# A change to a kernel

A Trainium2 kernel in Tile. Each change is traced through the code before it is run; then its result is given, and at the end why.

## The inputs

From the reference program:

~~~python
D_MODEL = 1024
BATCH = 1
SEQ = 512
DEPTH = 1
SC_WIDTH = D_MODEL // 4
SC_GROUPS = 4
SC_KERNEL = 3
SB_HEAD_DIM = 64
SB_HEADS = (D_MODEL // 4) // SB_HEAD_DIM
SB_WIDTH = SB_HEADS * SB_HEAD_DIM
SB_BLOCK = 128
SSM_INNER = D_MODEL // 2
SSM_HEAD_DIM = 64
SSM_HEADS = SSM_INNER // SSM_HEAD_DIM
SSM_GROUPS = 2
SSM_STATE = 64
SSM_CONV = 4
SSM_CHUNK = 256
SSM_CONV_DIM = SSM_INNER + 2 * SSM_GROUPS * SSM_STATE
N_BRANCH = 3
FFN_HIDDEN = -(-8 * D_MODEL // (3 * 256)) * 256
NORM_EPS = 1e-6
N_MOD = 6
PROJ_SIZES = (SC_WIDTH, SC_WIDTH, SC_WIDTH,
              SB_WIDTH, SB_WIDTH, SB_WIDTH,
              SSM_INNER, SSM_CONV_DIM, SSM_HEADS,
              D_MODEL, D_MODEL, D_MODEL)
IN_PROJ = sum(PROJ_SIZES)
kernel_name = "hybrid_shortconv_stickbreak_ssd_block"
_drawn_inputs = setup_inputs
def setup_inputs(seed: int = 0) -> dict:
    key = jax.random.key(seed)
    ks = jax.random.split(key, 24)
    f32 = jnp.float32
    def nrm(k, shape, fan_in):
        return jax.random.normal(k, shape, f32) * (fan_in ** -0.5)
    def gain(k, shape):
        return 1.0 + 0.05 * jax.random.normal(k, shape, f32)
    dt0 = jnp.exp(jax.random.uniform(ks[14], (DEPTH, SSM_HEADS), f32,
                                     jnp.log(1e-3), jnp.log(1e-1)))
    return {
        "x": jax.random.normal(ks[0], (BATCH, SEQ, D_MODEL), f32),
        "c": jax.random.normal(ks[1], (BATCH, D_MODEL), f32),
        "mod_w": nrm(ks[2], (DEPTH, D_MODEL, N_MOD * D_MODEL), D_MODEL),
        "mod_b": 0.02 * jax.random.normal(ks[3], (DEPTH, N_MOD * D_MODEL), f32),
        "g_pre_mix": gain(ks[4], (DEPTH, D_MODEL)),
        "g_post_mix": gain(ks[5], (DEPTH, D_MODEL)),
        "g_pre_ffn": gain(ks[6], (DEPTH, D_MODEL)),
        "g_post_ffn": gain(ks[7], (DEPTH, D_MODEL)),
        "w_in": nrm(ks[8], (DEPTH, D_MODEL, IN_PROJ), D_MODEL),
        "sc_conv_w": nrm(ks[9], (DEPTH, SC_KERNEL, SC_WIDTH), SC_KERNEL),
        "ssm_conv_w": nrm(ks[10], (DEPTH, SSM_CONV, SSM_CONV_DIM), SSM_CONV),
        "ssm_conv_b": 0.02 * jax.random.normal(ks[11], (DEPTH, SSM_CONV_DIM), f32),
        "ssm_dt_bias": dt0 + jnp.log(-jnp.expm1(-dt0)),
        "ssm_a_log": jnp.log(jax.random.uniform(ks[12], (DEPTH, SSM_HEADS), f32, 1.0, 16.0)),
        "ssm_d": 1.0 + 0.1 * jax.random.normal(ks[13], (DEPTH, SSM_HEADS), f32),
        "ssm_norm_w": gain(ks[15], (DEPTH, SSM_INNER)),
        "w_sc_out": nrm(ks[16], (DEPTH, SC_WIDTH, D_MODEL), SC_WIDTH),
        "w_sb_out": nrm(ks[17], (DEPTH, SB_WIDTH, D_MODEL), SB_WIDTH),
        "w_ssm_out": nrm(ks[18], (DEPTH, SSM_INNER, D_MODEL), SSM_INNER),
        "w_o": nrm(ks[19], (DEPTH, D_MODEL, D_MODEL), D_MODEL),
        "w_ffn_in": nrm(ks[20], (DEPTH, D_MODEL, 2 * FFN_HIDDEN), D_MODEL),
        "w_ffn_out": nrm(ks[21], (DEPTH, FFN_HIDDEN, D_MODEL), FFN_HIDDEN),
    }
def setup_inputs(seed=0):
    import zlib
    import numpy as np
    out = dict(_drawn_inputs(seed))
    spreads = {}
    factors = {'ssm_conv_b': 8.0, 'ssm_d': 8.0, 'ssm_norm_w': 5.535}
    for name, (base, spread) in spreads.items():
        noise = np.random.default_rng([zlib.crc32(name.encode()), seed]).standard_normal(out[name].shape)
        drawn = base * np.exp(spread * noise) if base else spread * noise
        out[name] = __import__('jax').numpy.asarray(drawn.astype(out[name].dtype))
    for name, factor in factors.items():
        out[name] = (out[name] * factor).astype(out[name].dtype)
    return out
~~~

## The kernel

This version passes the check below. Parts that the changes do not touch are left out, as marked.

~~~python
from contextlib import ExitStack, nullcontext
import concourse.bass as bass
import concourse.tile as tile
from concourse import mybir
from concourse._compat import with_exitstack
F32 = mybir.dt.float32
FR = mybir.dt.float32r
AF = mybir.ActivationFunctionType
ALU = mybir.AluOpType
PSUM = bass.MemoryType.PSUM
P = 128
T = 512
NTB = T // P
D = 1024
KD = D // P
# ... lines 16 to 26 left out
def hybrid_block(ctx: ExitStack, tc, x, c, mod_w, mod_b, g_pre_mix, g_post_mix, g_pre_ffn,
# ... lines 28 to 31 left out
    vec, act, pool, pe = nc.vector, nc.scalar, nc.gpsimd, nc.tensor
# ... lines 33 to 36 left out
    cp = ctx.enter_context(tc.tile_pool(name="cp", bufs=1))
    wp = ctx.enter_context(tc.tile_pool(name="wp", bufs=4))
    sm = ctx.enter_context(tc.tile_pool(name="sm", bufs=2))
    gp = ctx.enter_context(tc.tile_pool(name="gp", bufs=1))
    ps = ctx.enter_context(tc.tile_pool(name="ps", bufs=8, space=PSUM))
    def bank(name):
        return ps.tile([P, 512], F32, tag="bank", name=name)
    def half(hf):
        return slice(hf * 512, hf * 512 + 512)
    def blk(tb):
        return slice(tb * P, (tb + 1) * P)
    act.preload_act_table_set("natural_log_exp_and_others")
    hh = gp.tile([P, KD, T], FR, tag="h_hi", name="hh")
    hl = gp.tile([P, KD, T], FR, tag="h_lo", name="hl")
    tq = ctx.enter_context(tc.tile_pool(name="tq", bufs=1, side="right"))
    def q2(name, dt=F32):
        return tq.tile([P, 512], dt, tag="q2", name=name, bufs=12)
    ma = ExitStack()
    tp = ma.enter_context(tc.tile_pool(name="tp", bufs=1))
    def t2(name, dt=F32):
        return tp.tile([P, 512], dt, tag="t2", name=name, bufs=NT2)
    c8 = cp.tile([P, KD], F32, name="c8")
    nc.scalar.dma_start(c8, c[0].rearrange("(p r) -> p r", r=KD))
    def raw_tile():
        return wp.tile([P, 2048], F32, tag="wraw", name="wraw", bufs=3)
# ... lines 62 to 70 left out
    def load_wx(k):
        wr = [t2("wxr")[:, 0:256], t2("wxr")[:, 0:384]]
# ... lines 73 to 76 left out
    xn = [[t2("xn") for _ in range(2)] for _ in range(NTB)]
    wrs = {}
    for tb in range(NTB):
        for hf in range(2):
            nc.sync.dma_start(xn[tb][hf], x[blk(tb), half(hf)])
# ... lines 82 to 92 left out
    def load_rows(eng, parts):
        for r0, src in parts:
            s2 = src.rearrange("a (r q) -> (a r) q", q=P)
            r0 = r0 + 32 if r0 >= 32 else r0
            eng.dma_start(rows[r0:r0 + s2.shape[0], :], s2)
# ... lines 98 to 104 left out
    pool.affine_select(out=ident, in_=ident, compare_op=ALU.not_equal, fill=1.0, base=0,
                       pattern=[[-1, P]], channel_multiplier=1)
    ones = cp.tile([P, P], F32, name="ones")
    pool.memset(ones, 1.0)
    onesr = cp.tile([P, P], FR, name="onesr")
    pool.memset(onesr.bitcast(F32), 1.0)
    dtb = cp.tile([P, 8], F32, name="dtb")
    aneg = cp.tile([P, 8], F32, name="aneg")
    dsk = cp.tile([P, 8], F32, name="dsk")
    def load_late():
        load_rows(nc.gpsimd, late)
        nc.gpsimd.dma_start(dtb, ssm_dt_bias[0].partition_broadcast(P))
        nc.gpsimd.dma_start(aneg, ssm_a_log[0].partition_broadcast(P))
        nc.gpsimd.dma_start(dsk, ssm_d[0].partition_broadcast(P))
# ... lines 119 to 127 stand in the diff
        pe.matmul(o, wlo, xhi, start=False, stop=stop)
    def sigm(dst, src):
        act.activation(dst, src, AF.Exp, scale=-1.0)
        act.activation(dst, dst, AF.Ln, bias=one_c)
        act.activation(dst, dst, AF.Exp, scale=-1.0)
    chunks, pieces, raws = [], [], []
    at = {"dma": 0, "split": 0, "use": 0, "raw": 0}
    def w_cols(src, c0, n=256):
        chunks.append(("cols", [[(0, KD, src[:, c0:c0 + n])]], n, n // P))
    def w_rows(src, k0, nk, fs, ncol):
        chunks.append(("rows", [[(0, nk, src[k0 * P:(k0 + nk) * P, fs])]], ncol,
                       nk * ncol // 1024))
    def load_chunk():
        kind, groups, ncol, npc = chunks[at["dma"]]
        at["dma"] += 1
        if kind == "wino":
            pieces.extend((kind, None, None, g) for g in groups)
            return
        got = []
        for parts in groups:
            raw = raw_tile()[:, 0:KD * 256 if kind != "cols" else KD * ncol]
            raw = raw.rearrange("p (k n) -> p k n", n=ncol)
            for k0, nk, src in parts:
                src = src if kind == "mod" else src.rearrange("(k p) n -> p k n", k=nk)
                nc.sync.dma_start(raw[:, k0:k0 + nk, :], src)
            got.append(raw)
        if kind == "mod":
            raws.append(got[0])
# ... lines 156 to 167 stand in the diff
        nk = {"cols": KD, "v": 2, "rows": 1024 // n}[kind]
        hi = wp.tile([P, 1024], FR, tag="whi", name="whi")[:, 0:nk * n]
        lo = wp.tile([P, 1024], FR, tag="wlo", name="wlo")[:, 0:nk * n]
        hi = hi.rearrange("p (k n) -> p k n", n=n)
        lo = lo.rearrange("p (k n) -> p k n", n=n)
        ks = slice(j * nk, (j + 1) * nk)
        if kind == "cols":
            split(hi, lo, raw[:, :, blk(j)])
        else:
            split(hi[:, :, 0:ncol], lo[:, :, 0:ncol], raw[:, ks, :])
        if kind == "v":
            split(hi[:, :, 256:264], lo[:, :, 256:264], wdr[:, ks, :])
        pieces[at["split"]] = (hi, lo)
        at["split"] += 1
    def split_to(n):
        while at["split"] < min(n, n_pieces):
            with tc.high_priority() if at["split"] < 5 else nullcontext():
                split_piece()
    def piece():
        i = at["use"]
        at["use"] += 1
# ... lines 189 to 200 stand in the diff
    def wino_src(u, i, g):
        c0 = g * FFN + (2 * u + i) * P
        return w_ffn_in[:, c0:c0 + P].rearrange("(k p) n -> p k n", k=8)
    def wino_load(u, i):
        if i and u in (1, 2):
            units[u][i] = []
            for a in range(2):
                raw = late_pool["fp"].tile([P, 2, T], F32, tag="f4", name="rawf", bufs=NU)
                for g in range(2):
                    nc.sync.dma_start(raw[:, g].rearrange("p (k n) -> p k n", k=4),
                                      wino_src(u, i, g)[:, 4 * a:4 * a + 4])
                units[u][i].append(raw)
            return
        if i and u % 2 or (u, i) == (0, 1):
            raw = late_pool["fp"].tile([P, 2048], F32, tag="raw4", name="wraw", bufs=1)
        else:
            raw = raw_tile()
        raw = raw.rearrange("p (g k n) -> p g k n", g=2, k=8)
        for g in range(2):
# ... lines 220 to 248 stand in the diff
        at["raw"] += 1
        while len(raws) <= i:
            load_chunk()
        return raws[i]
    V = cp.tile([P, 72], F32, name="V")
    b1p = cp.tile([P, KD], F32, name="b1p")
    sc8 = cp.tile([P, KD], F32, name="sc8")
    ss = sm.tile([P, NTB, 2], F32, name="ss1", bufs=1)
    rs = sm.tile([P, NTB], F32, name="rs1", bufs=1)
    px = {}
    def start_pre(k):
        mw2 = mws.pop(k).rearrange("p r j n -> p r (j n)")
        acc = t2("smacc").rearrange("p (a n) -> p a n", a=2)
        for r in range(2):
            act.activation(acc[:, r, :], mw2[:, r], AF.Copy, scale=sc8[:, r:r + 1])
        return mw2, acc
    def start_mod(k, pre=None):
        mw2, acc = pre or start_pre(k)
        for r in range(2, KD):
            vec.scalar_tensor_tensor(acc[:, r % 2, :], mw2[:, r], sc8[:, r:r + 1],
                                     acc[:, r % 2, :], op0=ALU.mult, op1=ALU.add)
        out_ = sm.tile([P, 256], F32, tag="macc", name="macc")
        vec.tensor_tensor(out_, acc[:, 0, :], acc[:, 1, :], ALU.add)
        return out_
    def start_col(k, acc):
# ... lines 274 to 277 left out
        vec.tensor_scalar(col[:, 0:1], pm[:, 0:1], V[:, R_MODB + k:R_MODB + k + 1], None,
                          op0=ALU.add)
        vec.tensor_scalar(col[:, 1:2], pm[:, 1:2], b1p[:, k:k + 1],
                          V[:, R_GMIX + k:R_GMIX + k + 1], op0=ALU.add, op1=ALU.mult)
# ... lines 282 to 287 left out
    def start_lo(k, h32, ts):
        vec.tensor_tensor(hl[:, k, ts], h32[:, ts], hh[:, k, ts].bitcast(F32), ALU.subtract)
    def start_w(k):
        wr = wrs.pop(k)
        wh = wp.tile([P, NX * P], FR, tag="whi", name="wxh")
        wl = wp.tile([P, NX * P], FR, tag="wlo", name="wxl")
        for r_, cs in zip(wr, (slice(0, 256), slice(256, 640))):
            act.copy(wh[:, cs], r_)
            pool.tensor_tensor(wl[:, cs], r_, wh[:, cs].bitcast(F32), ALU.subtract)
# ... lines 297 to 304 left out
    def squares(tb, eng2):
        act.activation(t2("sqx"), xn[tb][0], AF.Square, accum_out=ss[:, tb, 0:1])
        if eng2 is act:
            act.activation(t2("sqx"), xn[tb][1], AF.Square, accum_out=ss[:, tb, 1:2])
        else:
            vec.scalar_tensor_tensor(t2("sqx"), xn[tb][1], 1.0, xn[tb][1], op0=ALU.mult,
                                     op1=ALU.mult, accum_out=ss[:, tb, 1:2])
    def x_scale(t0):
        tr = slice(t0, t0 + 2)
        vec.tensor_tensor(rs[:, tr], ss[:, tr, 0], ss[:, tr, 1], ALU.add)
        rstd_from(rs[:, tr], rs[:, tr], D)
        for tb in (t0, t0 + 1):
# ... lines 317 to 319 left out
    with tc.manual_schedule(engines={ET.PE, ET.DVE, ET.Activation, ET.Pool}):
        act.activation(sc8, c8, AF.Exp, scale=-1.0)
        vec.tensor_scalar(sc8, sc8, 1.0, None, op0=ALU.add)
# ... lines 323 to 331 left out
        h32 = t2("h32")
        vec.tensor_copy(V[:, 0:24], pv[:, 0:24])
        vec.tensor_scalar(b1p, V[:, R_MODB + 8:R_MODB + 16], 1.0, None, op0=ALU.add)
# ... lines 335 to 357 left out
        for k in range(KD):
# ... lines 359 to 376 left out
            if more:
# ... lines 378 to 380 left out
                h32 = t2("h32")
# ... lines 382 to 408 left out
    tmpt = t2("tmpt")
# ... lines 410 to 414 left out
    for q in range(2):
        s_ = t2("sel32")
        s4 = s_.rearrange("p (h t) -> p h t", h=4)
# ... lines 418 to 425 left out
    def ssm_conv(m, src):
        xp = tp.tile([P, T + 3], F32, tag="xp", name="xp", bufs=2)
        pool.memset(xp[:, 0:3], 0.0)
        act.copy(xp[:, 3:], src)
        cv = t2("cv")
        def wcol(k):
            return V[:, R_SSM + 6 * k + m:R_SSM + 6 * k + m + 1]
        vec.tensor_scalar(cv, xp[:, 3:], wcol(3), V[:, R_CB + m:R_CB + m + 1], op0=ALU.mult,
                          op1=ALU.add)
        for k in (2, 1, 0):
            vec.scalar_tensor_tensor(cv, xp[:, k:k + T], wcol(k), cv, op0=ALU.mult, op1=ALU.add)
        sigm(xs[m], cv)
# ... lines 438 to 443 left out
    def w_mod(part, hf, rh):
        n0 = part * D + hf * 512
        src = mod_w[:, n0:n0 + 512].rearrange("(p r) n -> p r n", r=KD)
        chunks.append(("mod", [[(0, 4, src[:, 4 * rh:4 * rh + 4, :])]], 512, 0))
    def w_proj(mp):
        cs = slice(mp * 256, (mp + 1) * 256)
        chunks.append(("cols", [[(0, 2, w_sc_out[:, cs]), (2, 2, w_sb_out[:, cs]),
# ... lines 451 to 453 left out
    chunks.append(("v", [[(0, KD, w_in[:, C_V:C_V + 256])]], 256, 4))
# ... lines 455 to 467 left out
    for _ in range(2):
# ... lines 469 to 471 left out
    for hf in range(2):
        for k0 in range(0, MF, 4):
# ... lines 474 to 486 left out
        for tb in range(NTB):
# ... lines 488 to 490 left out
    for tb in range(NTB):
# ... lines 492 to 501 left out
    vec.tensor_scalar(r_, e_, 2.0, None, op0=ALU.add)
# ... lines 503 to 510 left out
    vec.scalar_tensor_tensor(pl, pl, 1.0, r_, op0=ALU.add, op1=ALU.mult)
    vec.tensor_scalar(dt, dt, 0.0, None, op0=ALU.max)
    vec.scalar_tensor_tensor(dt, pl, 2.0, dt, op0=ALU.mult, op1=ALU.add)
# ... lines 514 to 538 left out
    def attention():
# ... lines 540 to 547 left out
        def first(pr, cb, heads, st):
            n = T - cb * P
            w = max(n, 256)
            pz = bank("pz")
            for j, h in enumerate(heads):
                for q_ in (qhi, qlo):
                    pe.matmul(pz[:, j * w:(j + 1) * w], khl[h][:, blk(cb)], q_[h][:, T - w:],
                              start=(j == 0 and q_ is qhi), stop=False, skip_group_check=True)
            zv = view(pz, cb, w)[:, :, w - n:]
            et = t2("sb_e")
            ev = view(et, cb, n)
            with tc.high_priority():
                act.activation(ev, zv, AF.Abs)
                act.activation(ev, ev, AF.Exp, scale=-1.0)
                act.activation(ev, ev, AF.Ln, bias=one_c)
                vec.scalar_tensor_tensor(ev, zv, 0.0, ev, op0=ALU.max, op1=ALU.add)
                causal(ev)
                def parts():
                    sh, sl = view(t2("sb_hi", FR), cb, n), view(t2("sb_lo", FR), cb, n)
                    vec.tensor_copy(sh, ev)
                    vec.tensor_tensor(sl, ev, sh.bitcast(F32), ALU.subtract)
                    return sh, sl
                mine = parts()
            after = [st.get((cb + 1, h)) for h in heads]
            if cb == 3:
                for j, h in enumerate(heads):
                    st[cb, h] = (ev[:, j:j + 1], mine[0], mine[1], ev)
            elif cb:
                if cb == 2:
                    pool.tensor_tensor(ev[:, :, P:], ev[:, :, P:], after[0][3], ALU.add)
                else:
                    pool.tensor_tensor(ev[:, :, P:], ev[:, :, P:], after[0][0], ALU.add)
                sums = parts()
                for j, h in enumerate(heads):
                    st[cb, h] = (ev[:, j:j + 1], sums[0], sums[1], ev)
            return zv, mine, after
# ... lines 584 to 600 left out
        def third(pr, cb, heads, av_):
            avs = [av_[:, e, :] for e in range(av_.shape[1])]
            if len(heads) < 2:
                if heads[0] % 2 == 0:
                    held.append(avs[0])
                    return
                avs.insert(0, held.pop())
            if cb == 3:
                po[pr] = bank("po")
            for e in range(2):
                pe.matmul(po[pr][own[e], cb * P:], vblk(cb, 2 * pr + e), avs[e],
                          start=(cb == 3), stop=(cb == 0), skip_group_check=True)
            if cb == 0:
                act.copy(ybh[pr], po[pr])
                vec.tensor_tensor(ybl[pr], po[pr], ybh[pr].bitcast(F32), ALU.subtract)
        po, held, two, three = {}, [], None, None
        units = []
        for pr in range(2):
            a, b, st = 2 * pr, 2 * pr + 1, {}
            units += [(pr, 3, (a, b), st), (pr, 2, (a, b), st), (pr, 1, (a,), st),
                      (pr, 1, (b,), st), (pr, 0, (a,), st), (pr, 0, (b,), st)]
        for u in units + [None, None]:
            nxt = u and u[:3] + first(*u)
# ... lines 624 to 626 left out
            two = nxt
# ... lines 628 to 634 left out
    def ssd():
# ... lines 636 to 650 left out
        for tb in (1, 3):
# ... lines 652 to 654 left out
        for tb in range(NTB):
# ... lines 656 to 662 left out
            if tb % 2:
                yield
        ptb = bank("ptb")
        for tb in range(2):
            pe.transpose(ptb[:, tb * P:(tb + 1) * P], xs[4][:, tb * P:(tb + 1) * P], ident)
        btok = tp.tile([P, 2, P], F32, name="btok", bufs=1)
        act.copy(btok, ptb[:, 0:256].rearrange("p (a n) -> p a n", a=2))
        pr = bank("pr")
        for tb in range(NTB):
            pe.transpose(pr[0:8, tb * P:(tb + 1) * P], acs[:, tb, :], ident)
        acr = t2("acr", FR)
        pool.memset(acr.bitcast(F32), 0.0)
        vec.tensor_copy(acr[0:8, :], pr[0:8, :])
        vec.tensor_tensor(acr[32:40, :], pr[0:8, :], acr[0:8, :].bitcast(F32), ALU.subtract)
        wend = sm.tile([P, 2, 8], F32, name="wend")
        vec.tensor_tensor(wend, acs[:, 4:5, :].to_broadcast([P, 2, 8]), acs[:, 0:2, :],
                          ALU.subtract)
        act.activation(wend, wend, AF.Exp)
        xend = []
        for tb in range(2):
            xe = t2("xend")
            vec.tensor_tensor(v8(xe), xdt[tb],
                              wend[:, tb, :].unsqueeze(2).to_broadcast([P, 8, 64]), ALU.mult)
            xend.append(xe)
        yield
        cbm = []
        for g in range(2):
            bz = bzs[g]
            for ch in range(2):
                m_ = q2("cbm")
# ... lines 693 to 698 left out
                act.copy(m_[:, 0:384], pcb[:, 0:384])
# ... lines 700 to 703 left out
                cbm.append(m_)
        yield
# ... lines 706 to 710 left out
        prev = t2("prev")
        pool.memset(prev, 0.0)
        for g in range(2):
            gs = slice(g * 64, (g + 1) * 64)
            act.copy(prev[gs, g * 256:(g + 1) * 256], pst[gs, 0:256])
        prev = v8(prev)
        yield
        def decays(h):
# ... lines 719 to 721 left out
            ce = t2("ce")
            act.activation(ce[:, 0:256], pb[:, 256:512], AF.Exp)
            decs = []
            for ch in range(2):
                dec = t2("dec")
                for j in range(2):
                    tb = 2 * ch + j
                    n = 256 - j * P
                    vec.tensor_scalar(dec[:, j * 256:j * 256 + n], pb[:, tb * P:tb * P + n],
                                      acs[:, tb, h:h + 1], 0.0, op0=ALU.subtract, op1=ALU.min)
# ... lines 732 to 734 left out
                decs.append(dec)
            vec.tensor_tensor(ce[:, 0:256], ce[:, 0:256], xs[5][:, 256:512], ALU.mult)
            return decs, ce
        def apply(m, two):
            py = bank("py")
            for ch in range(2):
                for j in range(2):
                    tb = 2 * ch + j
                    n = 256 - j * P
                    for e, (decs, ce) in enumerate(two):
# ... lines 745 to 747 left out
            for e, (decs, ce) in enumerate(two):
                pe.matmul(py[own[e], 256:512], prev[:, 2 * m + e, :], ce[:, 0:256], start=False,
                          stop=True, skip_group_check=True)
            y = t2("ys")
            vec.scalar_tensor_tensor(y, xs[m], dcol[:, m:m + 1], py, op0=ALU.mult, op1=ALU.add)
            ys.append(y)
        queue = []
        for h in range(8):
            queue.append(decays(h))
            yield
            if len(queue) > 2:
                apply(h // 2 - 1, (queue.pop(0), queue.pop(0)))
        apply(3, queue)
        yield
        while len(zs) < 4:
            yield
        for g in range(2):
            sq = [t2("sqy") for _ in range(2)]
# ... lines 766 to 769 left out
            pool.tensor_tensor(sq[0], sq[0], sq[1], ALU.add)
            sh, sl = t2("sqh", FR), t2("sql", FR)
            split(sh, sl, sq[0])
            yield
# ... lines 774 to 776 left out
            rg = t2("rg")
            rstd_from(rg, pg, 256)
            for j in range(2):
# ... lines 780 to 782 left out
                split(ych[m], ycl[m], ys[m])
        yield
# ... lines 785 to 790 left out
    yah = [q2("yah", FR) for _ in range(2)]
    yal = [q2("yal", FR) for _ in range(2)]
    cvs = []
    for m in range(2):
        p1 = bank("pscc")
        cm_tile(p1, piece())
        cc = t2("cc")
        act.copy(cc, p1)
        cvs.append(cc)
    pump()
    for m in range(2):
# ... lines 802 to 804 left out
        up = tp.tile([P, T + 3], F32, tag="xp", name="up", bufs=2)
# ... lines 806 to 811 left out
        for k in (1, 0):
            vec.scalar_tensor_tensor(cv, up[:, k:k + T], wcol(k), cv, op0=ALU.mult, op1=ALU.add)
    for m in range(2):
# ... lines 815 to 818 left out
        split(yah[m], yal[m], cvs[m])
    for m in range(4):
        pz = bank("pzz")
        cm_tile(pz, piece())
        sg = t2("sgz")
        sigm(sg, pz)
        vec.tensor_tensor(sg, sg, pz, ALU.mult)
        zs.append(sg)
        pump()
    def gate():
# ... lines 829 to 831 left out
        gt = t2("gate")
        sigm(gt, pgt)
        return gt
    gts = [gate() for _ in range(6)]
    G1 = [t2("G1") for _ in range(2)]
    SH, SC = [], []
    rows_of = {2: (G1, g_post_mix, 0.0), 3: (SH, None, 0.0), 4: (SC, g_pre_ffn, 1.0)}
    def mods_in_turn(steps, rest, parts_):
        def row(part, hf, am):
            dsts, gain, plus = rows_of[part]
            dst = dsts[hf]
# ... lines 843 to 845 left out
            if gain is None:
                act.copy(dst, pm)
            else:
                vec.scalar_tensor_tensor(dst, pm, plus, dst, op0=ALU.add, op1=ALU.mult)
        last = None
        for part, hf in steps:
            if hf == 0 and part in (3, 4):
                rows_of[part][0].extend(q2("SHSC") for _ in range(2))
# ... lines 854 to 857 left out
                                    gain[0, hf * 512:hf * 512 + 512].partition_broadcast(P))
            acc = sm.tile([P, 512], F32, tag="macc2", name="macc2", bufs=1)
            for rh in range(2):
                mw = mod_chunk()
                for r in range(4):
                    c_ = sc8[:, 4 * rh + r:4 * rh + r + 1]
                    if rh + r == 0:
                        act.activation(acc, mw[:, r], AF.Copy, scale=c_)
                    else:
                        vec.scalar_tensor_tensor(acc, mw[:, r], c_, acc, op0=ALU.mult,
                                                 op1=ALU.add)
                if rh == 0:
                    yield
                    if last is not None:
# ... lines 872 to 877 stand in the diff
            if rest:
                yield
        yield
        row(*last)
    mh, ml, merged = [], [], []
    def split_merged():
        mh.append(t2("mh", FR))
        ml.append(t2("ml", FR))
        split(mh[-1], ml[-1], merged.pop(0))
    sides.append(mods_in_turn([(p_, hf) for p_ in (2, 3, 4) for hf in range(2)], True,
                              lambda: (t2("mah", FR), t2("mah", FR))))
    for mp in range(4):
        nxt = []
        if mp < 3:
            nxt = [gate() for _ in range(6)]
        else:
            while sides:
                pump()
        for j in range(2):
            m = 2 * mp + j
            hi, lo = piece()
            acc = None
            for b, (k0, nk, bh, bl) in enumerate(((0, 2, yah, yal), (2, 2, ybh, ybl),
                                                  (4, 4, ych, ycl))):
                pb = bank("pbr")
                for k in range(nk):
                    mm3(pb, hi[:, k0 + k, :], lo[:, k0 + k, :], bh[k], bl[k], k == 0,
# ... lines 905 to 909 left out
                elif m < 7:
                    nc.gpsimd.dma_start(acc, gt, accum_op=ALU.add)
                else:
                    vec.tensor_tensor(acc, acc, gt, ALU.add)
            if merged:
                split_merged()
            merged.append(acc)
            if m == 7:
                split_merged()
        gts = nxt
    hbh = gp.tile([P, 4, 4, 256], FR, tag="h_hi", name="hbh")
    hbl = gp.tile([P, 4, 4, 256], FR, tag="h_lo", name="hbl")
    x1 = gp.tile([P, NTB, D], F32, tag="x16", name="x1")
    for tb in range(NTB):
        nc.gpsimd.dma_start(x1[:, tb, :], x[blk(tb), :])
    def wo_mm(pos, tb, w, k):
        for hf in range(2):
            mm3(pos[hf], mh[k][:, blk(tb)], ml[k][:, blk(tb)], w[0][:, 0, half(hf)],
                w[1][:, 0, half(hf)], k == 0, k == KD - 1)
    sts, xms = {}, {}
    def chain_sq(tb, pos):
        st = sts[tb] = sm.tile([P, 6], F32, tag="st", name="st", bufs=4)
        for hf in range(2):
            act.activation(t2("sq2"), pos[hf], AF.Square, accum_out=st[:, hf:hf + 1])
    def chain_norm(tb, pos):
        st = sts[tb]
        vec.tensor_tensor(st[:, 0:1], st[:, 0:1], st[:, 1:2], ALU.add)
# ... lines 937 to 951 stand in the diff
        rstd_from(st[:, 5:6], st[:, 3:4], D)
    def chain_h2(tb):
        for hf in range(2):
            vec.scalar_tensor_tensor(xms[tb][hf], xms[tb][hf], sts[tb][:, 5:6], SH[hf],
                                     op0=ALU.mult, op1=ALU.add)
    def h2_tr(tb):
        pts = []
        for q in range(2):
            pt = bank("pt2")
            for j in range(4):
                pe.transpose(pt[:, blk(j)], xms[tb][q][:, blk(j)], ident)
            pts.append(pt.rearrange("p (k t) -> p k t", k=4))
        return pts
    raws2 = {}
    def h2_tiles(tb):
        for q, p3 in enumerate(h2_tr(tb)):
            split(hbh[:, q, :, blk(tb)], hbl[:, q, :, blk(tb)], p3)
            raws2[q, tb] = q2("braw").rearrange("p (k t) -> p k t", k=4)
            act.copy(raws2[q, tb], p3)
    def late_mm(tb):
        for k in range(KD - LATE, KD):
            wo_mm(pos[tb], tb, ws[k], k)
    todo = []
    for tp2 in range(2):
        tbs = (2 * tp2, 2 * tp2 + 1)
        pos = {tb: [bank("pwo") for _ in range(2)] for tb in tbs}
        ws = {}
        for k in range(KD - LATE):
            ws[k] = piece()
            for tb in tbs:
                wo_mm(pos[tb], tb, ws[k], k)
            if todo and k >= 2:
                h2_tiles(todo.pop(0))
        for k in range(KD - LATE, KD):
            ws[k] = piece()
        if tp2:
            break
        for tb in tbs:
            late_mm(tb)
# ... lines 991 to 996 stand in the diff
    def f4_tile(name, dt=F32):
        return fp.tile([P, 2, T], dt, tag="f4", name=name, bufs=NU)
    def temp(tag, n, bufs=1):
        return fx.tile([P, n], F32, tag=tag, name=tag, bufs=bufs)
    lo_t, hi_t = slice(0, 256), slice(256, 512)
    tb_of = {1: 0, 2: 1, 3: 2, 5: 3}
# ... lines 1003 to 1010 stand in the diff
        at["use"] += 1
        split_to(i + ahead)
        hi, lo = pieces[wino0 + WINO.index((u, q))]
        flush()
        for g in range(2):
            cs = slice(g * 256, g * 256 + 256)
            for k in range(4):
                if q in tb_of:
                    xh, xl = hbh[:, tb_of[q], k, :], hbl[:, tb_of[q], k, :]
                else:
                    xh, xl = (t_[k // 2][:, k % 2, :] for t_ in tx[q])
                for part, (a_, b_) in enumerate(((hi, xh), (hi, xl), (lo, xh))):
                    pe.matmul(o[:, cs], a_[:, g, k, :], b_,
# ... lines 1024 to 1037 stand in the diff
        c2 = two(temp("c2", 1024))
        vec.tensor_tensor(c2[:, 0, :], p7, u2, ALU.add)
# ... lines 1040 to 1049 stand in the diff
        fls.append([lo[:, m, :] for m in range(2)])
    def f_split(u):
        if u < 4:
            for parts_ in (fhs, fls):
                parts_.append([q2("fparts", FR) for _ in range(2)])
            for m in range(2):
                split(fhs[u][m], fls[u][m], f4s[u][:, m, :])
        else:
            f_parts(u, *[fo.tile([P, 2, T], FR, tag="f4o", name="fparts", bufs=4) if u < 6
                         else f4_tile("fparts", FR) for _ in range(2)])
    f4s, fhs, fls, pts = [], [], [], {}
# ... lines 1061 to 1200 stand in the diff
    def mah_late():
        t_ = wp.tile([P, 1024], FR, tag="whi", name="mah")
        return t_[:, 0:512], t_[:, 512:1024]
    so = sm.tile([P, NTB, 4], F32, name="so", bufs=1)
    y0 = gp.tile([P, NTB, 512], F32, tag="h_hi", name="y0")
    tt = gp.tile([P, 8, 512], F32, tag="h_lo", name="tt")
    G2 = [tt[:, 0, :], tt[:, 1, :]]
    rows_of[5] = (G2, g_post_ffn, 0.0)
    def fo_mm(o, tb, w, k0, cs):
        for k in range(2):
            mm3(o[:, cs], fhs[k0 // 2][k][:, blk(tb)], fls[k0 // 2][k][:, blk(tb)],
                w[0][:, k, cs], w[1][:, k, cs], k0 + k == 0, k0 + k == MF - 1)
    NPF = MF // 2
    for hf in range(2):
# ... lines 1215 to 1218 left out
        for i in range(NPF - LATE):
# ... lines 1220 to 1224 left out
            if hf == 0:
                if i == 0:
                    sides.append(mods_in_turn([(5, hf) for hf in range(2)], False, mah_late))
# ... lines 1228 to 1232 left out
        for tb, acc, cs in groups:
# ... lines 1234 to 1242 left out
            if cs.stop < 512:
                vec.tensor_tensor(so[:, tb, 0:1], so[:, tb, 0:1], so[:, tb, 1:2], ALU.add)
            if n == 1:
                vec.tensor_scalar(so[:, tb, 3:4], so[:, tb, 0:1], 1.0 / D, EPS, op0=ALU.mult,
                                  op1=ALU.add)
            if cs.stop < 512:
                continue
            xt = x1[:, tb, :]
# ... lines 1251 to 1254 left out
            def fin(eng, ys_, c0, n_):
                eng.scalar_tensor_tensor(xt[:, c0:c0 + n_], ys_, r, xt[:, c0:c0 + n_],
                                         op0=ALU.mult, op1=ALU.add)
# ... lines 1258 to 1265 left out
def kernel(**inputs):
# ... lines 1267 to 1270 left out
    arrays, args = {}, []
    for name in _INS:
        a = _np.ascontiguousarray(inputs[name])
        arrays[f"in_{name}_dram"] = a
        args.append(nc.dram_tensor(f"in_{name}_dram", a.shape, mybir.dt.from_np(a.dtype),
                                   kind="ExternalInput").ap())
    for i, (shape, dtype) in enumerate(_OUTS):
        args.append(nc.dram_tensor(f"out_{i}_dram", shape, mybir.dt.from_np(_np.dtype(dtype)),
                                   kind="ExternalOutput").ap())
    with tile.TileContext(nc) as tc:
        hybrid_block(tc, *args)
    r = _run(nc, [arrays], core_ids=[0])
    return r.results[0]["out_0_dram"]
~~~

## The check

Each version is built for the chip and then run in the instruction-level simulator with its race detector on. The run must end, and the outputs must be finite and agree with the reference within bounds. A version can fail by a data race, a semaphore race, a deadlock, NaN or inf, wrong values, a read of memory that it has not written, or a refusal by the build. The simulator fills memory that was never written with NaN and refuses most reads of bytes that still belong to an earlier tile. Tile gives a tile its slot at its first write; tiles of one tag take their slots in the order in which the code first writes them, while other ready work may be reordered; a deadlock over slots is found when the kernel is built.

## Change 1, to the kernel above

~~~diff
--- before.py
+++ after.py
@@ -119,9 +119,16 @@
     def rstd_from(dst, ssum, n):
         act.activation(dst, ssum, AF.Ln, scale=1.0 / n, bias=eps_c)
         act.activation(dst, dst, AF.Exp, scale=-0.5)
-    def split(hi, lo, src):
+    lows_ = []
+    def split(hi, lo, src, defer=False):
         act.copy(hi, src)
-        vec.tensor_tensor(lo, src, hi.bitcast(F32), ALU.subtract)
+        if defer:
+            lows_.append(lambda: vec.tensor_tensor(lo, src, hi.bitcast(F32), ALU.subtract))
+        else:
+            vec.tensor_tensor(lo, src, hi.bitcast(F32), ALU.subtract)
+    def lows():
+        while lows_:
+            lows_.pop(0)()
     def mm3(o, whi, wlo, xhi, xlo, start, stop):
         pe.matmul(o, whi, xhi, start=start, stop=False)
         pe.matmul(o, whi, xlo, start=False, stop=False)
@@ -156,12 +163,12 @@
         for j in range(npc):
             for raw in got:
                 pieces.append((kind, raw, ncol, j))
-    def split_piece():
+    def split_piece(defer=False):
         while at["split"] >= len(pieces):
             load_chunk()
         kind, raw, ncol, j = pieces[at["split"]]
         if kind == "wino":
-            pieces[at["split"]] = wino_piece(*j)
+            pieces[at["split"]] = wino_piece(*j, defer)
             at["split"] += 1
             return
         n = {"cols": P, "v": 264, "rows": ncol}[kind]
@@ -189,12 +196,12 @@
         split_to(i + LOOK)
         return pieces[i]
     NU = MF // 2
-    WINO = [(u, q) for u in range(3) for q in (1, 2)]
+    WINO = [(0, 1), (1, 1), (0, 2), (2, 1), (1, 2), (2, 2)]
     WINO += [(u, q) for q in (5, 7, 6, 4) for u in range(2)]
-    WINO += [(0, 3), (2, 5), (1, 3), (2, 4), (2, 7), (2, 6)]
-    WINO += [(3, 5), (3, 1), (3, 4), (2, 3), (3, 6), (3, 7), (3, 2)]
+    WINO += [(0, 3), (2, 5), (1, 3), (2, 4), (3, 5), (2, 6), (3, 1), (2, 7), (3, 4), (2, 3)]
+    WINO += [(3, q) for q in (6, 2, 7)]
     for u in range(4, NU):
-        WINO += [(u, 5), (u - 1, 3)] + [(u, q) for q in (1, 4, 6, 7, 2)]
+        WINO += [(u, 5), (u - 1, 3)] + [(u, q) for q in (1, 4, 6, 2, 7)]
     WINO.append((NU - 1, 3))
     units = {u: {} for u in range(NU)}
     late_pool = {}
@@ -220,29 +227,42 @@
             nc.sync.dma_start(raw[:, g], wino_src(u, i, g))
         units[u][i] = [raw[:, :, 4 * a:4 * a + 4].rearrange("p g k n -> p g (k n)")
                        for a in range(2)]
-    def wsum(u, eng):
+    def wsum_tile():
+        return late_pool["fx"].tile([P, 2, 512], F32, tag="wsum", name="wsum", bufs=2)
+    def wsum(u):
         un = units[u]
-        un["s"] = late_pool["fx"].tile([P, 2, 512], F32, tag="wsum", name="wsum", bufs=2)
-        eng.tensor_tensor(un["s"], un[1][0], un[1][1], ALU.add)
-    def wsum3(u, eng):
+        un["s"] = wsum_tile()
+        if u > 1:
+            vec.tensor_tensor(un["s"], un[1][0], un[1][1], ALU.add)
+            return
+        for g in range(2):
+            nc.sync.dma_start(un["s"][:, g].rearrange("p (k n) -> p k n", k=4),
+                              wino_src(u, 1, g)[:, 0:4])
+        nc.gpsimd.dma_start(un["s"], un[1][1], accum_op=ALU.add)
+        nc.gpsimd.dma_start(un[1][0], un[0][0], accum_op=ALU.add)
+    def wino_piece(u, q, defer=False):
         un = units[u]
-        eng.tensor_tensor(un[1][0], un[1][0], un[0][0], ALU.add)
-    def wino_piece(u, q):
-        un = units[u]
-        for i in range(2 if u > 2 else q in (1, 2)):
+        for i in (1, 0) if u > 2 and q != 3 else range(q in (1, 2)):
             if i not in un:
                 wino_load(u, i)
-        if q == 5 and u > 1:
-            wsum(u, vec)
-        if u > 1 and q == (7 if u == 2 else 4):
-            wsum3(u, vec)
         src = {1: (0, 0), 2: (0, 1), 4: (1, 1), 7: (1, 0)}.get(q)
         src = un[src[0]][src[1]] if src else un["s"]
         hi = wp.tile([P, 1024], FR, tag="whi", name="whi").rearrange("p (g n) -> p g n", g=2)
         lo = wp.tile([P, 1024], FR, tag="wlo", name="wlo").rearrange("p (g n) -> p g n", g=2)
-        split(hi, lo, src)
+        split(hi, lo, src, True)
         if q in (5, 6):
-            nc.gpsimd.dma_start(un["s"], un[0][q - 5], accum_op=ALU.add)
+            lows_.append(lambda: nc.gpsimd.dma_start(un["s"], un[0][q - 5], accum_op=ALU.add))
+        if not defer:
+            lows()
+        i = WINO.index((u, q)) + 1
+        nxt = WINO[i] if i < len(WINO) else (0, 0)
+        if nxt[1] == 5 and nxt[0] > 1:
+            for k in (1, 0) if nxt[0] > 2 else ():
+                if k not in units[nxt[0]]:
+                    wino_load(nxt[0], k)
+            wsum(nxt[0])
+        if u > 1 and q == 6:
+            vec.tensor_tensor(un[1][0], un[1][0], un[0][0], ALU.add)
         return [t_.rearrange("p g (k n) -> p g k n", k=4) for t_ in (hi, lo)]
     def mod_chunk():
         i = at["raw"]
@@ -872,6 +892,8 @@
                         row(*last)
             nc.gpsimd.dma_start(acc[0:1, :], mod_b[n0:n0 + 512].unsqueeze(0), accum_op=ALU.add)
             yield
+            if not rest:
+                yield
             am = parts_()
             split(*am, acc)
             last = (part, hf, am)
@@ -937,15 +959,16 @@
         rstd_from(st[:, 2:3], st[:, 0:1], D)
         for hf in range(2):
             vec.tensor_tensor(pos[hf], pos[hf], G1[hf], ALU.mult)
-    def chain_x1(tb, pos, junk, engs=(vec, vec)):
-        st, xms[tb] = sts[tb], []
-        xvs = [x1[:, tb, half(hf)] for hf in range(2)]
-        for hf, xv in enumerate(xvs):
+    def chain_x1(tb, pos, junk):
+        st = sts[tb]
+        for hf in range(2):
+            xv = x1[:, tb, half(hf)]
             vec.scalar_tensor_tensor(xv, pos[hf], st[:, 2:3], xv, op0=ALU.mult, op1=ALU.add)
             act.activation(junk(), xv, AF.Square, accum_out=st[:, 3 + hf:4 + hf])
-        for hf, xv in enumerate(xvs):
-            xms[tb].append(q2("xm"))
-            engs[hf].tensor_tensor(xms[tb][hf], xv, SC[hf], ALU.mult)
+    def chain_xm(tb):
+        xms[tb] = [q2("xm") for _ in range(2)]
+        for hf in range(2):
+            vec.tensor_tensor(xms[tb][hf], x1[:, tb, half(hf)], SC[hf], ALU.mult)
     def chain_norm2(tb):
         st = sts[tb]
         vec.tensor_tensor(st[:, 3:4], st[:, 3:4], st[:, 4:5], ALU.add)
@@ -991,6 +1014,7 @@
             chain_sq(tb, pos[tb])
             chain_norm(tb, pos[tb])
             chain_x1(tb, pos[tb], lambda: t2("sq2"))
+            chain_xm(tb)
             chain_norm2(tb)
             chain_h2(tb)
             todo.append(tb)
@@ -1003,8 +1027,9 @@
     tx = {}
     later = []
     def flush():
-        while later:
-            later.pop(0)()
+        go, later[:] = later[:], []
+        for f_ in go:
+            f_()
     wino0 = at["use"]
     def step(u, q, o, start, stop, ahead=4):
         i = at["use"]
@@ -1024,14 +1049,14 @@
                               start=(start and g + k + part == 0),
                               stop=(stop and k == 3 and part == 2), skip_group_check=True)
     def gated(dst, g, u, sg):
-        sigm(sg, g)
-        def products():
-            vec.tensor_tensor(dst, sg, g, ALU.mult)
-            vec.tensor_tensor(dst, dst, u, ALU.mult)
-        later.append(products)
+        def function():
+            s_ = sg()
+            act.activation(s_, g, AF.Silu)
+            later.append(lambda: vec.tensor_tensor(dst, s_, u, ALU.mult))
+        later.append(function)
     def gated_m0(f4, c_, hi_tokens):
         t0 = 256 * hi_tokens
-        gated(f4[:, 0, t0:t0 + 256], c_[:, 0:256], c_[:, 256:512], temp("sg0", 256))
+        gated(f4[:, 0, t0:t0 + 256], c_[:, 0:256], c_[:, 256:512], lambda: temp("sg0", 256))
     def two(t_):
         return t_.rearrange("p (a t) -> p a t", a=2)
     def gated_m1(f4, p4, p5, p7, u2):
@@ -1040,10 +1065,12 @@
         vec.scalar_tensor_tensor(c2[:, 1, :], p5, -1.0, c2[:, 0, :], op0=ALU.mult,
                                  op1=ALU.subtract)
         vec.tensor_tensor(c2[:, 0, :], p4, c2[:, 0, :], ALU.subtract)
-        gated(two(f4[:, 1, :]), c2[:, :, 0:256], c2[:, :, 256:512], two(temp("sg1", 512)))
-    def third_of(f4, p5, u2):
+        gated(two(f4[:, 1, :]), c2[:, :, 0:256], c2[:, :, 256:512],
+              lambda: two(temp("sg1", 512)))
+    def third_of(u, p5, u2):
+        step(u, 3, p5, False, True)
         vec.tensor_tensor(u2, p5, u2, ALU.add)
-        gated_m0(f4, u2, 1)
+        gated_m0(f4s[u], u2, 1)
     def f_parts(u, hi, lo):
         split(hi, lo, f4s[u])
         fhs.append([hi[:, m, :] for m in range(2)])
@@ -1061,140 +1088,165 @@
     rest = ctx.enter_context(ExitStack())
     rest.enter_context(tc.manual_schedule(engines={ET.PE, ET.DVE, ET.Activation, ET.Pool}))
     if True:
+        def begin(n):
+            while at["split"] < wino0 + n:
+                split_piece(True)
         late_mm(2)
         chain_sq(2, pos[2])
         chain_norm(2, pos[2])
         late_mm(3)
-        chain_x1(2, pos[2], lambda: t2("sq2"), (pool, pool))
-        split_to(wino0 + 2)
+        begin(2)
+        chain_x1(2, pos[2], lambda: t2("sq2"))
+        lows()
+        chain_xm(2)
         chain_sq(3, pos[3])
         chain_norm2(2)
+        chain_norm(3, pos[3])
         ma.close()
         fp = ctx.enter_context(tc.tile_pool(name="fp", bufs=1, reuse_waits="tile"))
         fxs = ExitStack()
         fx = fxs.enter_context(tc.tile_pool(name="fx", bufs=1, reuse_waits="tile"))
         late_pool.update(fp=fp, fx=fx)
-        split_to(wino0 + 3)
-        chain_h2(2)
-        chain_norm(3, pos[3])
-        for u in range(3):
-            wino_load(u, 1)
         pb_ = {1: [], 5: [], 6: [], 7: [], 4: []}
-        def fresh(q, ahead=4):
+        def fresh(q, ahead=0):
             u = len(pb_[q])
             pb_[q].append(bank(f"pf{q}"))
             step(u, q, pb_[q][-1], True, True, ahead)
         u2s = [temp("u2", 512, 2) for _ in range(2)] + [f4_tile("u2f")[:, 0, :]]
-        def first(u, ahead):
-            fresh(1, ahead)
+        def first(u):
+            fresh(1)
             act.copy(u2s[u], pb_[1][u])
+        def sixth(ahead=0):
+            u = len(pb_[6])
+            fresh(6, ahead)
+            vec.tensor_tensor(u2s[u], pb_[6][u], u2s[u], ALU.add)
         ta, b22, t3_ = (f4_tile(n) for n in ("tar", "b22", "t3r"))
         def k4(t_, u):
             return t_[:, u, :].rearrange("p (k t) -> p k t", k=4)
         def tx_tiles(q):
             tx[q] = [[q2("tx", FR).rearrange("p (k t) -> p k t", k=2) for _ in range(2)]
                      for _ in range(2)]
-        def parts_of(q, t_, u):
+        def parts_of(q, t_, u, defer=False):
             for k0 in (0, 2):
                 ts = slice(u * P, (u + 1) * P)
                 h_, l_ = (t__[k0 // 2][:, :, ts] for t__ in tx[q])
-                split(h_, l_, k4(t_, u)[:, k0:k0 + 2, :])
+                split(h_, l_, k4(t_, u)[:, k0:k0 + 2, :], defer)
         tks = [slice(u * P, (u + 1) * P) for u in range(2)]
         def t1_of(u):
             vec.tensor_tensor(k4(ta, u), raws2[0, u], pts[u][0], ALU.subtract)
-            split(hbh[:, 3, :, tks[u]], hbl[:, 3, :, tks[u]], k4(ta, u))
+            split(hbh[:, 3, :, tks[u]], hbl[:, 3, :, tks[u]], k4(ta, u), True)
             act.copy(k4(b22, u), pts[u][1])
-        first(0, 3)
-        chain_x1(3, pos[3], lambda: temp("sg1", 512), (vec, pool))
-        step(0, 2, pb_[1][0], False, True, 3)
+            lows()
+        for u in range(3):
+            wino_load(u, 1)
+            if u < 2:
+                wsum(u)
+        begin(3)
+        first(0)
+        lows()
+        begin(4)
+        first(1)
+        chain_x1(3, pos[3], lambda: temp("sg1", 512))
+        chain_h2(2)
+        step(0, 2, pb_[1][0], False, True, 0)
         pts[0] = h2_tr(2)
-        first(1, 3)
-        wsum(0, pool)
+        lows()
+        begin(5)
         chain_norm2(3)
+        chain_xm(3)
+        lows()
         chain_h2(3)
-        step(1, 2, pb_[1][1], False, True, 3)
+        first(2)
+        begin(6)
         t1_of(0)
-        first(2, 3)
+        step(1, 2, pb_[1][1], False, True, 0)
         pts[1] = h2_tr(3)
-        wsum(1, pool)
+        begin(7)
         t1_of(1)
-        step(2, 2, pb_[1][2], False, True, 3)
-        wsum3(0, pool)
+        step(2, 2, pb_[1][2], False, True, 0)
+        begin(8)
+        lows()
+        act.preload_act_table_set("silu_and_others")
+        fresh(5)
         tx_tiles(7)
         for u in range(2):
             vec.tensor_tensor(k4(t3_, u), k4(b22, u), pts[u][0], ALU.subtract)
-            parts_of(7, t3_, u)
-        for u in range(2):
-            pool.tensor_tensor(k4(ta, u), k4(ta, u), k4(b22, u), ALU.add)
-        f4s.append(f4_tile("f4"))
-        gated_m0(f4s[0], pb_[1][0], 0)
-        fresh(5, 3)
-        wsum3(1, pool)
-        for u in range(1, 3):
+            parts_of(7, t3_, u, True)
+        lows()
+        begin(9)
+        for u in range(3):
             f4s.append(f4_tile("f4"))
             gated_m0(f4s[u], pb_[1][u], 0)
             flush()
-        fresh(5, 3)
+        lows()
+        fresh(5)
         tx_tiles(6)
+        begin(10)
         for u in range(2):
-            parts_of(6, ta, u)
-        fresh(7, 3)
+            vec.scalar_tensor_tensor(k4(ta, u), k4(ta, u), -1.0, k4(b22, u), op0=ALU.mult,
+                                     op1=ALU.subtract)
+            parts_of(6, ta, u, True)
+        lows()
+        fresh(7)
+        begin(11)
+        lows()
+        fresh(7)
+        begin(12)
         for u in range(2):
-            pool.tensor_tensor(k4(ta, u), raws2[1, u], k4(ta, u), ALU.subtract)
-        fresh(7, 3)
+            vec.tensor_tensor(k4(ta, u), raws2[1, u], k4(ta, u), ALU.add)
+        lows()
         tx_tiles(4)
+        sixth()
         for u in range(2):
-            fresh(6, 3 + u)
-            vec.tensor_tensor(u2s[u], u2s[u], pb_[6][u], ALU.subtract)
+            parts_of(4, ta, u, True)
+        lows()
+        begin(13)
+        lows()
+        sixth(3)
         for u in range(2):
-            parts_of(4, ta, u)
-        for u in range(2):
-            fresh(4)
+            fresh(4, 4 - u)
             gated_m1(f4s[u], pb_[4][u], pb_[5][u], pb_[7][u], u2s[u])
             split(hbh[:, 2, :, tks[u]], hbl[:, 2, :, tks[u]], k4(b22, u))
-        step(0, 3, pb_[5][0], False, True)
-        third_of(f4s[0], pb_[5][0], u2s[0])
-        fresh(5)
-        step(1, 3, pb_[5][1], False, True)
-        third_of(f4s[1], pb_[5][1], u2s[1])
-        fresh(4)
-        fresh(7)
-        fresh(6)
-        vec.tensor_tensor(u2s[2], u2s[2], pb_[6][2], ALU.subtract)
-        gated_m1(f4s[2], pb_[4][2], pb_[5][2], pb_[7][2], u2s[2])
-        p5, u2, third = pb_[5][2], u2s[2], None
-        def third_at(u, p5, u2):
-            step(u, 3, p5, False, True)
-            third_of(f4s[u], p5, u2)
-        third = lambda args=(2, p5, u2): third_at(*args)
+        third_of(0, pb_[5][0], u2s[0])
+        fresh(5, 4)
+        third_of(1, pb_[5][1], u2s[1])
+        fresh(4, 4)
+        third = None
         for u in range(3, NU):
             f4s.append(f4_tile("f4"))
             last = u == NU - 1
             p5 = bank("pf5")
             step(u, 5, p5, True, True)
-            if u > 3:
+            if u == 3:
+                sixth(4)
+            else:
                 third()
             if last:
                 t_ = fp.tile([P, 2, 2, T], FR, tag="raw4", name="fparts", bufs=1)
                 f_parts(0, t_[:, 0], t_[:, 1])
-            p1, u2 = bank("pf1"), temp("u2", 512, 2)
+            p1 = bank("pf1")
             step(u, 1, p1, True, True)
-            act.copy(u2, p1)
+            if u == 3:
+                fresh(7, 4)
+                gated_m1(f4s[2], pb_[4][2], pb_[5][2], pb_[7][2], u2s[2])
+            p6 = bank("pf6")
+            act.copy(p6, p1)
             p4 = bank("pf4")
             step(u, 4, p4, True, True)
             if u == 3:
-                third()
-            p6 = bank("pf6")
-            step(u, 6, p6, True, True)
-            vec.tensor_tensor(u2, u2, p6, ALU.subtract)
+                third_of(2, pb_[5][2], u2s[2])
+            step(u, 6, p6, False, True)
+            u2 = temp("u2", 512, 2)
+            act.copy(u2, p6)
+            step(u, 2, p1, False, True)
+            gated_m0(f4s[u], p1, 0)
             p7 = bank("pf7")
             step(u, 7, p7, True, True)
             gated_m1(f4s[u], p4, p5, p7, u2)
-            step(u, 2, p1, False, True)
-            gated_m0(f4s[u], p1, 0)
-            third = lambda args=(u, p5, u2): third_at(*args)
+            third = lambda a_=(u, p5, u2): third_of(*a_)
         f_split(1)
         third()
+        flush()
     flush()
     fxs.close()
     fo = ctx.enter_context(tc.tile_pool(name="fo", bufs=1, reuse_waits="tile"))
~~~

### Trace

1. Hunks in order.
 - `split` gains `defer`, and `lows_`/`lows()` hold the `lo` subtractions.
 - `split_piece` passes `defer` on to `wino_piece`.
 - `WINO` is reordered.
 - `wsum` for u < 2 becomes a load and two accumulating DMAs; `wsum_tile` (tag wsum, 2 slots) is new. The `un[1][0]` update moves to q == 6, and loads run ahead of the next q = 5.
 - `mods_in_turn` gains a `yield`.
 - `chain_x1` loses its SC products to `chain_xm`.
 - `flush` takes a snapshot of `later`.
 - `gated` becomes two stages using `Silu`, with lazy `sg0`/`sg1` tiles.
 - `third_of` takes u and does its own step.
 - The main block gains `begin(n)`, a negated tile for q = 6, and PSUM seeding by `act.copy(p6, p1)`.

2. Weight piece order. The steps before the loop run (0,1), (1,1), (0,2), (2,1), (1,2), (2,2), (0,5), (1,5), (0,7), (1,7), (0,6), (1,6), (0,4), (1,4), (0,3), (2,5), (1,3), (2,4). `WINO` indices 0 to 17 name the same pairs. whi and wlo have 4 slots.
 - First: `begin(3)` makes piece 2 before piece 0 is used, so 3 slots are held.
 - Middle: `begin(9)` makes piece 8 in piece 4's slot, and `step(1, 2, ...)` has already used piece 4.
 - Last: `fresh(4, 4)` has index 12 and splits up to 16. Piece 15 takes piece 11's slot, which `sixth(3)` used.
 No cycle arises here.

3. Is any `lo` read before its deferred write? Piece 2 comes from `begin(3)`, and `lows()` follows `first(0)`, ahead of `step(0, 2)`. Piece 5 comes from `begin(6)`, and `t1_of(0)` calls `lows()` ahead of `step(2, 2)`. Pieces 8 and 12 likewise have a `lows()` before `fresh(7)` and `fresh(4)`. In `split`, each lambda binds that call's own `lo, src, hi`. Every consumer has its writer emitted earlier.

4. Weight sums. For u = 0 and 1, `un["s"]` is loaded from `wino_src(u, 1, g)[:, 0:4]`, which is the content of `un[1][0]`, and then `un[1][1]` is accumulated. `un[0]` exists after `begin(2)`, since pieces (0,1) and (1,1) load it. The accumulating DMAs are issued from gpsimd, where the Trainium skill's DMA page places accumulation; Tile adds the waits. For u = 2 the order is 5, 4, 6, 7, so `un[1][0]` is updated after the sum read it and before q = 7. For u = 3 the order 5, 1, 4, 6, 2, 7 does the same.
 Slots of wsum: s of u = 2 is made after piece (0,3), the last reader of s of u = 0. s of u = 3 follows (2,4), which is after (1,3). s of u = 4 follows (3,7), after (2,3). These fit in 2 slots.

5. Signs. `ta` becomes -(ta + b22), so the q = 6 products are negated and `sixth` adds instead of subtracting. The q = 4 tile was raws2 - ta and is now raws2 + ta. In the loop, u2 is p1 plus the negated p6. The values agree.

6. `act.copy(p6, p1)` followed by `step(u, 6, p6, False, True)`. ScalarE may write fp32 PSUM. The Trainium skill's PSUM page says that a matmul without `first_mm` adds only where the bit is set, and that ScalarE does not set it. The seed is nonzero, so the bank's last TensorE use matters. A `step` with start=True clears once and then writes both 256-column halves, leaving all 512 columns set. A bank last used by `h2_tr` could hold clear bits if its transposes each clear. Between `h2_tr(3)` and the first p6 lie fourteen full `pf` banks over eight slots: three pf5 (0 to 2), three pf7, three pf6, three pf4, plus p5 and p1 of u = 3. Whether each `pt2` slot was among them depends on the allocator's choice. This stays a possible fault, not a certain one.

7. The two-stage `gated`. `flush` does `go, later[:] = later[:], []`, so work appended during a flush waits for the next flush. `function` runs `Silu` at one flush, and its product runs at the following one. Each `step` calls `flush()` once. For `gated_m0` in `for u in range(3)`: after u = 0 `later` is [P0]; after `gated_m0(f4s[1], ...)` it is [P0, F1]; the flush emits P0, then F1 asks for `sg0`. One slot of `sg0` suffices, because `sg()` is called lazily and P0 comes first.

8. Does `c2` have the same protection? `gated_m1` begins with `c2 = two(temp("c2", 1024))`, and `temp(tag, n, bufs=1)` gives one slot. The tile is asked for and written at once, not lazily. The product reads `c2[:, :, 256:512]` as `u`. The loop is:
 `for u in range(2): fresh(4, 4 - u); gated_m1(f4s[u], ...); split(...)`.
 - u = 0: `gated_m1` writes c2(0) on DVE; `later` = [F0].
 - u = 1: the step of `fresh(4, 3)` flushes [F0]. F0 emits `Silu` on ACT and appends P0; `later` = [P0]. That flush has taken its snapshot, so P0 stays.
 - `gated_m1` for u = 1 then emits `vec.tensor_tensor(c2[:, 0, :], p7, u2, ALU.add)` into c2(1), its first write.
 - P0, `vec.tensor_tensor(dst, s_, u, ALU.mult)` with u inside c2(0), is emitted only at the flush in `third_of(0, ...)`'s step.
 No other flush lies between: `split` and `wino_piece` do not call `flush()`, and `lows()` holds other work.

9. Can c2(1) get its slot? The slot is freed when every accessor of c2(0) has run, and P0 is one. The block runs under `manual_schedule` with `ET.DVE` among its engines, so DVE keeps the written order: the first write of c2(1) stands before P0. That write waits for c2(0)'s release, the release waits for P0, and P0 waits behind the write on the same engine. In the old code the product was queued directly in `later`, so the flush inside u = 1's step emitted it before c2(1). The new second stage removes exactly that order.

10. Later uses of c2. `gated_m1` for u = 2 follows `third_of(0)`, `fresh(5)`, `third_of(1)` and more steps, so P1 is out by then. For u = 3, `step(3, 4)` emits F2 and `third_of(2)`'s step emits P2 before the next c2. The single bad place is between u = 0 and u = 1.

11. Remaining places. `chain_xm(2)` writes `xms[2]` before `chain_h2(2)` reads it, and `chain_xm(3)` precedes `chain_h2(3)`. The added `yield` only delays work on the part 5 path. `sixth`'s add takes one PSUM input, which VectorE allows. Neither gives an earlier failure.

12. Forecast: the c2 slot cycle holds on any schedule that keeps DVE in written order, and it is found at build time, before any PSUM value from step 6 could matter. A deadlock over slots is expected.

Verdict before the run: it deadlocks (chance of passing: 8 in 100).

### Result

The version deadlocked.

~~~text
DeadlockException: Deadlock detected!
Tile wraw_4646 (needed by I-4647, InstDMACopy from kernel.py::227) is waiting for a slot of tag 'wraw' (without tag= or offset=, a tile's tag is its name) of pool 'wp' (bufs=3); all of that tag's slots are held by wraw_3839, wraw_4352, wraw_4643.
Tile wraw_4877 (needed by I-4878, InstDMACopy from kernel.py::227) is waiting for a slot of tag 'raw4' of pool 'fp' (bufs=1); all of that tag's slots are held by wraw_4349.
Tile c2_4335 (needed by I-4336, InstTensorTensor from kernel.py::1064) is waiting for a slot of tag 'c2' (without tag= or offset=, a tile's tag is its name) of pool 'fx' (bufs=1); all of that tag's slots are held by c2_4302.
If the tiles on a line above must be live at the same time, raise bufs= for their tag or give some of them another tag.
  line 1332, in kernel: with tile.TileContext(nc) as tc:
~~~

## Trying a fix

Steps 8 and 9 found this: c2_4302 is the `c2` of u = 0, c2_4335 (line 1064) that of u = 1. The `wraw` and `raw4` waits, both from line 227, are likely later loads stuck behind it. The repair tried here emits u = 0's product before that write.

~~~diff
--- before.py
+++ after.py
@@ -1206,4 +1206,5 @@
         for u in range(2):
             fresh(4, 4 - u)
+            flush()
             gated_m1(f4s[u], pb_[4][u], pb_[5][u], pb_[7][u], u2s[u])
             split(hbh[:, 2, :, tks[u]], hbl[:, 2, :, tks[u]], k4(b22, u))
~~~

At u = 1 the step has emitted the `Silu`, so the added `flush()` emits its product before the next `c2` write; at u = 0 `later` is empty. Other `c2`, `sg0`, `sg1` and `u2` turnovers already have their products out. No tile or space is added. The seeded `p6` banks, whose written-bits rest on allocator order, are the main risk that the deadlock hid, beside values never yet checked. Chance of passing: 77 in 100.

The patched version passed the check.

The run confirms that one `flush()` before the second `c2` write clears the deadlock, the two load waits included, and that no later fault fails the check; the patched version was not run on a chip. The patch cures the fault. It gives up only the delay of one product to the `flush()` in `third_of(0, ...)`'s step. Another place was `gated_m1`, ahead of its `c2` line; two `c2` slots would need room that the printed lines do not show.

## Why change 1 failed

The deciding rule comes from the code: `temp` gives tag `c2` one slot, and Tile gives a tile its slot at its first write, so where that write is on an engine kept in written order, every reader of the old tile on the same engine has to be emitted before it. Before the change, `gated` queued the products straight into `later`, and the single `flush()` of the next step emitted them in time.

On a chip. The build stops while the instructions are being ordered, so no program exists and nothing reaches a chip.

The trace in hindsight. Steps 8 and 9 decided it and hold: `later` goes from [F0] to [P0] across one flush, and the cycle closes on DVE. Step 10, on the later uses of `c2`, holds too. Step 9 rested on `manual_schedule` keeping the written order for DVE, whose code is not printed; the message fits it. Step 6's doubt about `act.copy(p6, p1)` as a PSUM seed was not reached in the failing version, since the build stopped. The patched version keeps those lines and passed in the simulator, which follows the written-bits; that settles nothing about the chip.

To carry over. When queued work gains a second deferred stage, count the flushes between a single-slot tile's first write, its last queued reader and the next first write of that tag on an engine kept in written order.
